# A change to a kernel

A Trainium2 kernel in Tile. Each change is traced through the code before it is run; then its result is given, and at the end why.

## The inputs

From the reference program:

~~~python
D_MODEL = 1024
BATCH = 1
SEQ = 1024
DEPTH = 2
GRID_W = 64
CTX_LEN = 256
NORM_EPS = 1e-6
ROPE_BASE = 10000.0
Q_BLOCK = 128
MLA_HEADS = 6
MLA_Q_RANK = 256
MLA_KV_RANK = 128
MLA_NOPE = 64
MLA_ROPE = 32
MLA_V = 64
MLA_WIDTH = MLA_HEADS * MLA_V
MLA_SCALE = (MLA_NOPE + MLA_ROPE) ** -0.5
SWA_HEADS = 6
SWA_KV_HEADS = 2
SWA_REP = SWA_HEADS // SWA_KV_HEADS
SWA_HEAD_DIM = 64
SWA_WINDOW = 128
SWA_WIDTH = SWA_HEADS * SWA_HEAD_DIM
SWA_SCALE = SWA_HEAD_DIM ** -0.5
CONV_CH = 256
CONV_K = 3
MIX_WIDTH = MLA_WIDTH + SWA_WIDTH + CONV_CH
IN_SPLITS = (MLA_Q_RANK, MLA_KV_RANK, MLA_ROPE, SWA_WIDTH, SWA_KV_HEADS * SWA_HEAD_DIM, SWA_KV_HEADS * SWA_HEAD_DIM, CONV_CH, CONV_CH, CONV_CH)
IN_WIDTH = sum(IN_SPLITS)
N_EXPERTS = 16
EXPERT_FF = 512
EC_CAPACITY_FACTOR = 2
N_MOD = 6
DEPTH_2 = 1
HEAD_DIM = 64
ROPE_THETA = 10000.0
F32 = jnp.float32
A_HEADS = 4
A_QK = HEAD_DIM
A_V = 2 * HEAD_DIM
A_QBLOCK = 128
B_HEADS = 4
B_DK = HEAD_DIM // 2
B_DV = HEAD_DIM
C_HEADS = 4
def setup_inputs(seed=0):
    out = dict(first_inputs(seed))
    for name, value in second_inputs(seed + 1).items():
        if name != "x":
            out[name + "_2"] = value
    return out
def setup_inputs(seed=0):
    import zlib
    import numpy as np
    out = dict(_drawn_inputs(seed))
    spreads = {}
    factors = {'norm1_g': 4.068,
     'mla_q_norm_g': 8.0,
     'mla_kv_norm_g': 8.0,
     'swa_sink': 8.0,
     'norm2_g': 4.836,
     'norm1_g_2': 7.752,
     'norm2_g_2': 4.635,
     'diff_lambda_2': 3.752,
     'diff_sub_g_2': 8.0,
     'gla_w_decay_2': 3.201,
     'gla_b_decay_2': 7.338,
     'gla_norm_g_2': 8.0,
     'na_rel_bias_2': 64.0,
     'b_router_group_2': 7.837,
     'b_router_expert_2': 8.0,
     'final_g_2': 8.946}
    for name, (base, spread) in spreads.items():
        noise = np.random.default_rng([zlib.crc32(name.encode()), seed]).standard_normal(out[name].shape)
        drawn = base * np.exp(spread * noise) if base else spread * noise
        out[name] = jnp.asarray(drawn.astype(out[name].dtype))
    for name, factor in factors.items():
        out[name] = (out[name] * factor).astype(out[name].dtype)
    return out
~~~

## The kernel

This version passes the check below. Parts that the changes do not touch are left out, as marked.

~~~python
import itertools
import math
from contextlib import ExitStack
import numpy as np
import concourse.bass as bass
import concourse.tile as tile
from concourse import mybir
from concourse.bass import ds
from concourse.masks import make_identity
F32 = mybir.dt.float32
F32R = mybir.dt.float32r
BF16 = mybir.dt.bfloat16
I32 = mybir.dt.int32
U32 = mybir.dt.uint32
AF = mybir.ActivationFunctionType
ALU = mybir.AluOpType
AX = mybir.AxisListType
PSUM = bass.MemoryType.PSUM
DRAM = bass.MemoryType.DRAM
P = 128
D = 1024
KD = D // P
# ... lines 23 to 27 left out
LT = NL // P
# ... lines 29 to 32 left out
CAP = 96
OVER = 21
LISTS = N_EXP2 + OVER
# ... lines 36 to 41 left out
def constants():
# ... lines 43 to 48 left out
    tok = np.concatenate([cos, cos, -sin, sin], -1)
# ... lines 50 to 74 left out
    oh = np.zeros((32, 64, 64))
    for d in range(31):
        oh[d] = (kc - qc) == d - 15
    start = np.clip(qc - 8, 0, 48)
    oh[31] = np.where((kc >= start) & (kc < start + 16), 0.0, MASKED)
# ... lines 80 to 92 left out
class Builder:
    def __init__(self, ctx, tc, I, C, out):
        self.ctx, self.tc, self.nc, self.I, self.C, self.out = ctx, tc, tc.nc, I, C, out
# ... lines 96 to 116 left out
    def pool(self, name, bufs=1, **kw):
# ... lines 118 to 140 left out
        V = self.nc.vector
# ... lines 142 to 153 left out
        for _ in range(3):
# ... lines 155 to 162 left out
    def columns(self, pool, psum, rows, name):
# ... lines 164 to 166 left out
        at = 0
# ... lines 168 to 190 left out
    def modulation(self, mod, ct, w, b, groups, raw, s, psum, tag="macc", hold=False):
# ... lines 192 to 209 left out
        acc, bias = [], []
# ... lines 211 to 235 left out
    def norm_all(self, order, src, rows, ht, s, raw, bank, cols, pre=None, ahead=False, given=None):
        nc = self.nc
        n = len(order)
        X, R, state = {}, {}, {}
# ... lines 240 to 269 left out
        def scales(i0):
            ss, w, two = R.pop((i0, "s"))
            r = self.rstd(s, ss[:, 0, :w], w, D, "n2" if two else "n", ss[:, 1, :w] if two else None)
            keep = s.tile([P, 2], F32, name="nr", bufs=3)
# ... lines 274 to 389 left out
    def feature_jobs(self, jobs, ht, s, ps, width=P, parts=1):
        todo = [(f, j) for f, js in jobs for j in js]
        raws, W = {}, {}
# ... lines 393 to 442 left out
        nc, I = self.nc, self.I
# ... lines 444 to 675 left out
        nc, I, d = self.nc, self.I, self.d1
# ... lines 677 to 707 left out
    def mla(self, li, full, mix, fill):
        nc, I, d = self.nc, self.I, self.d1
# ... lines 710 to 714 left out
        with self.pool("a1") as s, self.pool("a1p", space=PSUM) as ps:
# ... lines 716 to 718 left out
                return ps.tile([P, 512], F32, name="S", tag="S", bufs=4)
            fill = fill(s, bank) if fill else iter(())
            kh = [[s.tile([96, NT], F32R, name=f"kh{b}{i}") for i in range(2)] for b in range(2)]
            V = s.tile([P, TT, 6, P], F32R, name="V")
# ... lines 723 to 784 left out
            def scores(i):
                kind, h, t = U[i]
                sA = [sbank() for j in range(3 if kind == "L" else 2)]
                if kind == "L":
                    tk = slice(t * P, (t + 1) * P)
                    S = [(0, sA[0]), (512, sA[1]), (1024, sA[2][:, :256])]
# ... lines 791 to 801 left out
                else:
                    S = []
# ... lines 804 to 869 left out
            def push(i):
                kind, h, t = U[i]
                u = st[i]
                if kind == "C":
                    def run():
# ... lines 875 to 943 left out
        nc, I, d = self.nc, self.I, self.d1
# ... lines 945 to 995 left out
    def wo_prep(self, w_o, **side):
# ... lines 997 to 1000 left out
        def parts(pool, width=D, bufs=2, eng=None):
# ... lines 1002 to 1023 left out
    def swa(self, li, full, mix, xsrc):
        nc, I, d, a2 = self.nc, self.I, self.d1, self.a2t
# ... lines 1026 to 1029 left out
        with self.pool("a2") as s, self.pool("a2p", space=PSUM) as ps:
# ... lines 1031 to 1036 left out
            H = [(t, g, hh) for g in range(2) for t in q_tiles for hh in range(3)]
            st, un = {}, {}
            def scores(i):
# ... lines 1040 to 1044 left out
                S = ps.tile([P, 1024], F32, name="S", tag="S", bufs=2)
# ... lines 1046 to 1094 left out
            def sinks(i):
# ... lines 1096 to 1099 left out
                nc.scalar.activation(es, es, AF.Exp)
# ... lines 1101 to 1104 left out
            def tail(i):
# ... lines 1106 to 1114 left out
                nc.gpsimd.tensor_tensor(y, x[:, :, 0:64], v["r"].unsqueeze(2).to_broadcast([P, 3, 64]), op=ALU.mult)
                self.store(mixv[:, t, 384 + 192 * g:576 + 192 * g], y)
            n = len(H)
            extra = list(a2["later"])
# ... lines 1119 to 1155 left out
    def out_stage(self, tiles, mix_load, nt_major, group, xs, xd, h2d, router, handler, name="o", first=None, early=None, rush=True, ready=None):
# ... lines 1157 to 1162 left out
        with es:
            s = es.enter_context(self.pool(name + "s"))
            ps = es.enter_context(self.pool(name + "p", space=PSUM))
            G, X, M, MT, Y, H = {}, {}, {}, {}, {}, {}
            def bank():
                return ps.tile([P, 4, P], F32, name="tr", tag="tr", bufs=3)
            def fetch(i):
                t = tiles[i]
                x = s.tile([P, D], F32, name="x", bufs=4)
                M[i] = mix_load(s, t)
# ... lines 1173 to 1190 left out
            def mtr(i):
                m, cvt = M.pop(i)
# ... lines 1193 to 1259 left out
            if ready:
                X[0], M[0] = ready
# ... lines 1262 to 1305 left out
    def ec_route(self, dst):
        nc = self.nc
        def handler(s, lg, t, lt):
# ... lines 1309 to 1312 left out
            def b():
                nb = s.tile([P, 1], F32, name="ecnb", bufs=2)
                nc.vector.reduce_max(nb, v["l"], axis=AX.X, negate=True)
                e = v["e"] = s.tile([P, 16], F32, name="ece", bufs=2)
                den = s.tile([P, 1], F32, name="ecd", bufs=2)
                nc.scalar.activation(e, v["l"], AF.Exp, bias=nb, accum_out=den)
# ... lines 1319 to 1326 left out
    def topk_lat(self, aff, val, idx):
        nc = self.nc
        for r in range(16):
            c = slice(8 * r, 8 * r + 8)
            nc.vector.max(out=val[:, c], in_=aff)
            nc.vector.max_index(out=idx[:, c], in_max=val[:, c], in_values=aff)
            if r < 15:
                nc.vector.match_replace(out=aff, in_to_replace=val[:, c], in_values=aff, imm_value=-1.0)
            yield
    def topk_merge(self, s, val, idx, n, psum, keep):
# ... lines 1337 to 1340 left out
        tr = psum()
# ... lines 1342 to 1345 left out
        rev = psum()
        nc.tensor.matmul(rev[:, 0:32], lhsT=self.anti, rhs=both[:, :, 32:48], start=True, stop=True)
        ge = s.tile([P, 16], I32, name="tkg")
        nc.vector.tensor_tensor(ge, both[:, 0, 0:16], rev[:, 0:16], op=ALU.is_ge)
        vT = keep.tile([P, 16], F32, name="vT")
# ... lines 1351 to 1353 left out
        nc.vector.copy_predicated(pick, ge, both[:, 1, 0:16])
        iT = keep.tile([P, 16], I32, name="iT")
        nc.vector.tensor_copy(iT, pick)
        self.top = (vT, iT)
    def topk_ctx(self, aff, s, psum, keep):
        nc = self.nc
        val = s.tile([16, 32], F32, name="tcv")
        idx = s.tile([16, 32], U32, name="tci")
        for r in range(4):
            c = slice(8 * r, 8 * r + 8)
            nc.vector.max(out=val[:, c], in_=aff)
            nc.vector.max_index(out=idx[:, c], in_max=val[:, c], in_values=aff)
            if r < 3:
                nc.vector.match_replace(out=aff, in_to_replace=val[:, c], in_values=aff, imm_value=-1.0)
            yield
        both = s.tile([16, 2, 4, 32], F32, name="tcb")
        nc.vector.tensor_copy(both[:, 0], val.unsqueeze(1).to_broadcast([16, 4, 32]))
        nc.vector.tensor_copy(both[:, 1], idx.unsqueeze(1).to_broadcast([16, 4, 32]))
        tr = psum()
        nc.tensor.transpose(tr[:, 0:16], both[:, 0].rearrange("p a b -> p (a b)"), self.ident[:16, :16])
        nc.tensor.transpose(tr[:, 16:32], both[:, 1].rearrange("p a b -> p (a b)"), self.ident[:16, :16])
        vT = keep.tile([P, 16], F32, name="vTc")
# ... lines 1376 to 1378 left out
        gi = keep.tile([P, 4], I32, name="gic")
        for j in range(4):
            nc.vector.tensor_copy(gi[32 * j:32 * j + 32], rep[32 * j:32 * j + 32].rearrange("p (g j) -> p j g", j=4)[:, j, :])
        si = keep.tile([P, 16], I32, name="sic")
        nc.vector.tensor_scalar(si, rep, 4.0, self.quarter, op0=ALU.mult, op1=ALU.add)
        self.topc = (vT, gi, si)
        yield
    def gather(self, out, table, idx):
        self.got = self.nc.gpsimd.indirect_dma_start(out=out, out_offset=None, in_=table,
                                                     in_offset=bass.IndirectOffsetOnAxis(ap=idx, axis=0))
    def scatter_add(self, table, idx, in_):
        self.nc.gpsimd.indirect_dma_start(out=table, out_offset=bass.IndirectOffsetOnAxis(ap=idx, axis=0),
                                          in_=in_, in_offset=None, compute_op=ALU.add)
    def experts(self, s, ps, mats, idx, gate, xt, h2, gate_row, small=None):
        nc = self.nc
        n, m, order, R, fetch = mats.n, mats.m, mats.order, mats.R, mats.fetch
        W, XT, ACC, HID = {}, {}, {}, {}
        def split(j, half, eng=None):
# ... lines 1397 to 1405 left out
            eng.tensor_tensor(lo, r[:, c], hi.bitcast(F32), op=ALU.subtract)
            W[j, half] = (hi, lo)
# ... lines 1408 to 1428 left out
        def gu(e, kind, j, half):
            if half == 0:
                ACC[e, kind] = ps.tile([P, 512], F32, name="gu", tag="gu", bufs=3)[:m]
            acc, (hi, lo) = ACC[e, kind], W.pop((j, half))
# ... lines 1433 to 1450 left out
        def down(e, j, half):
            if half == 0:
                ACC[e] = [ps.tile([P, 512], F32, name="y", tag="y", bufs=2)[:m] for _ in range(2)]
            h, (hi, lo) = HID[e, "t"], W.pop((j, half))
# ... lines 1455 to 1460 left out
        def finish(e):
            yo = last.pop() if last else s.tile([m, D], F32, name="yo", bufs=2)
            for i in range(2):
                c = slice(512 * i, 512 * i + 512)
                nc.vector.scalar_tensor_tensor(yo[:, c], ACC[e][i], gate(e), gb[:m, c], op0=ALU.mult, op1=ALU.mult)
# ... lines 1466 to 1491 left out
        for j, (kind, e) in enumerate(order):
# ... lines 1493 to 1532 left out
    def block1_tail(self, li, xsrc, xl, xc, mod, mix, update_ctx, fill):
        nc, I = self.nc, self.I
        h2 = self.dram(f"h2_{li}", [NL, D])
        h2c = self.dram(f"h2c_{li}", [NC_, D]) if update_ctx else None
        lat = list(range(CT, TT))
        row = lambda r, i: self.mrow(mod, r, i)
        with self.pool("keep", side="right") as keep, self.pool("early", side="right") as early:
            aff = keep.tile([48, NL // 2], F32, name="aff")
            nc.gpsimd.memset(aff, -1.0)
            val = keep.tile([48, P], F32, name="tkv")
            idx = keep.tile([48, P], U32, name="tki")
            affc = keep.tile([16, NC_], F32, name="affc")
# ... lines 1545 to 1565 left out
            raws, at = [], iter(range(KD))
            def part_load():
                k = next(at, None)
# ... lines 1569 to 1574 left out
            for i, _ in enumerate(og):
# ... lines 1576 to 1583 left out
            with self.pool("mo") as s, self.pool("mop", space=PSUM) as ps:
# ... lines 1585 to 1589 left out
                run = self.experts(s, ps, mats, lambda e: self.top[1][:, e:e + 1], lambda e: self.top[0][:, e:e + 1], xl, h2, row(0, 5), small)
                bank = lambda: ps.tile([P, 4, P], F32, name="tr", tag="tr", bufs=2).rearrange("p a b -> p (a b)")
                done = itertools.count()
                def step():
# ... lines 1594 to 1601 left out
                    if k == 3:
                        next(run)
# ... lines 1604 to 1606 left out
                self.topk_merge(keep, val, idx, NL // 2, bank, keep)
                for _ in range(4):
                    step()
                next(run)
                if update_ctx:
                    for _ in self.topk_ctx(affc, keep, bank, keep):
# ... lines 1613 to 1615 left out
                next(run)
                self.mark("moe")
                for _ in run:
                    yield
    def project2(self, xsrc, mod, fill, after):
        nc, I = self.nc, self.I
        w_in = I["w_in_2"][0]
        ctx2 = I["ctx_2"][0]
        d = self.d2 = {"qa": self.dram("qa", [512, NT]), "ka": self.dram("ka", [512, NT]), "va": self.dram("va", [NT, 512]),
                       "qn": self.dram("qn", [256, NT]), "kn": self.dram("kn", [256, NT]), "vn": self.dram("vn", [NT, 256]),
                       "r": self.dram("rb", [NL, 256]), "mix": self.dram("mix2", [NL, D])}
        lat = list(range(CT, TT))
# ... lines 1628 to 1630 left out
        with es:
# ... lines 1632 to 1638 left out
            g = {"V": g_.tile([P, TT, 256], F32, name="V")}
# ... lines 1640 to 1644 left out
            def weights(c0, o0, n, room=raw):
# ... lines 1646 to 1648 left out
                return lambda eng: eng.tensor_tensor(lo, rv, hi.bitcast(F32), op=ALU.subtract)
# ... lines 1650 to 1663 left out
            for f, eng in zip(rest, (nc.vector, nc.gpsimd, nc.vector)):
# ... lines 1665 to 1667 left out
            for i, t in enumerate(order):
# ... lines 1669 to 1696 left out
            for f in (norm, fill):
                for _ in f:
                    pass
# ... lines 1700 to 1714 left out
            for i, _ in enumerate(feat):
# ... lines 1716 to 1751 left out
    def gla(self, g, gs, bank, psu):
        nc, I, C = self.nc, self.I, self.C
        V, k, q, gl = (g[n] for n in ("V", "k", "q", "gl"))
# ... lines 1755 to 1758 left out
        tri = s1.tile([P, 2, P], F32, name="tri")
        self.load(tri, C["tri"][:, 0:2, :])
# ... lines 1761 to 1764 left out
        self.load(wd[32:33, :], I["gla_b_decay_2"][0].rearrange("a n -> (a n)").unsqueeze(0))
        s = s1
        B = [s.tile([P, NT], F32, name=f"B{e}") for e in range(2)]
        S = [s.tile([P, LT, 64], F32, name=f"S{e}") for e in range(2)]
        t1 = ExitStack()
        z_ = t1.enter_context(self.pool("g2z", side="right"))
        yield
        for t0 in range(0, TT, 4):
# ... lines 1773 to 1783 left out
            nc.scalar.activation(az[:, :w], az[:, :w], AF.Exp, scale=-1.0)
# ... lines 1785 to 1787 left out
            nc.vector.tensor_tensor(zm[:, :w], zm[:, :w], az[:, :w], op=ALU.subtract)
            yield
            yield
            for e in range(2):
                acc = flat()
                for t in range(w):
                    nc.tensor.matmul(acc[:, t * P:(t + 1) * P], lhsT=zm[:, t, e * P:(e + 1) * P], rhs=tri[:, e, :], start=True, stop=True)
# ... lines 1795 to 1797 left out
        for e in range(2):
# ... lines 1799 to 1801 left out
            nc.scalar.activation(ee, end, AF.Exp)
            kt = z_.tile([P, TT, P], F32, name="kt", bufs=1)
            nc.gpsimd.tensor_tensor(kt, end.unsqueeze(2).to_broadcast([P, TT, P]), bv, op=ALU.subtract)
            yield
            nc.scalar.activation(kt, kt, AF.Exp)
# ... lines 1807 to 1816 left out
            order = list(range(TT)) if e == 0 else [1, 0] + list(range(TT - 1, CT - 1, -1))
            prev = None
            for i, t in enumerate(order[:-1]):
# ... lines 1820 to 1825 left out
                if i % 8 == 7 or i == TT - 2:
                    for j in range(i - i % 8, i + 1):
                        nxt = order[j + 1]
                        dst = S[e][:, nxt - CT, :] if nxt >= CT else z_.tile([P, 64], F32, name="sx", bufs=2)
# ... lines 1830 to 1837 left out
        t1.close()
# ... lines 1839 to 1847 left out
        H = LT // 2
        for c0 in (0, H):
            hl = slice(c0 * P, (c0 + H) * P)
            hk = slice(NC_ + c0 * P, NC_ + (c0 + H) * P)
            rt = s.tile([P, H, 256], F32, name="rt", bufs=1)
            self.load(rt, self.d2["r"][hl].rearrange("(t p) n -> p t n", p=P))
            A = s.tile([P, H, 4, P], F32, name="A", bufs=1)
            qx = []
            for e in range(2):
                x = s.tile([P, H * P], F32, name=f"qx{e}", bufs=1)
                nc.scalar.activation(x, B[e][:, hk], AF.Exp)
                nc.gpsimd.tensor_tensor(x, x, q[:, hl], op=ALU.mult)
                qx.append(x)
            rv = rt.rearrange("p t (h n) -> p (t h) n", n=64)
            nc.gpsimd.tensor_tensor(rv, rv, gg.unsqueeze(1).to_broadcast([P, 4 * H, 64]), op=ALU.mult)
# ... lines 1863 to 1871 left out
            yield from products(k[:, hk], q[:, hl], lambda a, acc: nc.vector.tensor_tensor(a, acc, d2.unsqueeze(1).to_broadcast([P, H, P]), op=ALU.mult))
            bf, bb = B[0][:, hk], B[1][:, hk]
            pend = None
            for li, b in enumerate(LEVELS):
                E = s.tile([P, 2, H * P], F32, name="E", bufs=2)
                def v(x):
                    return x.rearrange("p (g two n) -> p g two n", two=2, n=b)
                f, bk, eq, ek = v(bf), v(bb), v(E[:, 0]), v(E[:, 1])
                shape = [P, H * P // (2 * b), b]
                rf = f[:, :, 0, b - 1:b].to_broadcast(shape)
                rb = bk[:, :, 1, 0:1].to_broadcast(shape)
                nc.gpsimd.tensor_tensor(eq[:, :, 1, :], f[:, :, 1, :], rf, op=ALU.subtract)
                nc.gpsimd.tensor_tensor(eq[:, :, 0, :], bk[:, :, 0, :], rb, op=ALU.subtract)
                nc.vector.tensor_tensor(ek[:, :, 0, :], rf, f[:, :, 0, :], op=ALU.subtract)
                nc.vector.tensor_tensor(ek[:, :, 1, :], rb, bk[:, :, 1, :], op=ALU.subtract)
# ... lines 1887 to 1889 left out
                nc.scalar.activation(E, E, AF.Exp)
                nc.gpsimd.tensor_tensor(E[:, 0], E[:, 0], q[:, hl], op=ALU.mult)
                nc.vector.tensor_tensor(E[:, 1], E[:, 1], k[:, hk], op=ALU.mult)
                yield
                pend = products(E[:, 1], E[:, 0], lambda a, acc, li=li: nc.vector.copy_predicated(a, lm[:, li, :].unsqueeze(1).to_broadcast([P, H, P]), acc))
# ... lines 1895 to 1897 left out
            for h in range(4):
                hs = slice(32 * h, 32 * h + 32)
                u = flat()
                for c in range(H):
# ... lines 1902 to 1904 left out
                    for j in range(2):
                        nc.tensor.matmul(dst, lhsT=qx[j][hs, cs], rhs=S[j][hs, c0 + c, :], start=False, stop=j == 1, tile_position=(32 * h, 0))
# ... lines 1907 to 1913 left out
            nc.vector.reduce_sum(ss, sq.rearrange("p (h n) -> p h n", n=64), axis=AX.X)
# ... lines 1915 to 1917 left out
            nc.gpsimd.tensor_tensor(ov, ov, r.unsqueeze(2).to_broadcast([P, 4 * H, 64]), op=ALU.mult)
            nc.vector.tensor_tensor(o, o, rt, op=ALU.mult)
            self.store(self.d2["mix"][hl, 512:768].rearrange("(t p) n -> p t n", p=P), o)
# ... lines 1921 to 1925 left out
        nc, I = self.nc, self.I
# ... lines 1927 to 1947 left out
    def na_prep(self):
# ... lines 1949 to 1972 left out
        def split(h, kr, qr):
# ... lines 1974 to 1977 left out
            nc.gpsimd.tensor_tensor(K[1], kr, K[0].bitcast(F32), op=ALU.subtract)
            nc.gpsimd.tensor_tensor(Q[64:128], qr, Q[0:64].bitcast(F32), op=ALU.subtract)
        cur = loads(0)
        V = a["V"] = s.tile([P, TT, 256], F32, name="V")
# ... lines 1982 to 1991 left out
    def neighborhood(self, prep, fill):
# ... lines 1993 to 1995 left out
        with self.pool("nal", side="right") as s, self.pool("nap", space=PSUM) as ps:
# ... lines 1997 to 1999 left out
            def scores(i):
# ... lines 2001 to 2006 left out
                S = [ps.tile([P, 512], F32, name="S", tag="S", bufs=4) for _ in range(2)]
                K, Q = a["K"][h], a["Q"][h]
                for o, k0, w in ((S[0][:, 0:256], 0, 256), (S[0][:, 256:512], kb, 256), (S[1][:, :n - 256], kb + 256, n - 256)):
                    for j in range(2):
                        nc.tensor.matmul(o, lhsT=Q[:, tk], rhs=K[j][:, k0:k0 + w], start=j == 0, stop=j == 1)
                T = s.tile([P, 832], F32, name="T", bufs=4)
                nc.scalar.activation(T[:, 0:256], S[0][:, 0:256], AF.Copy, scale=0.125)
                nc.vector.scalar_tensor_tensor(T[:, 256:512], S[0][:, 256:512], 0.125, bm[:, 0:256], op0=ALU.mult, op1=ALU.add)
                nc.vector.scalar_tensor_tensor(T[:, 512:256 + n], S[1][:, :n - 256], 0.125, bm[:, 256:n], op0=ALU.mult, op1=ALU.add)
                nm = s.tile([P, 1], F32, name="nm", bufs=4)
                nc.vector.reduce_max(nm, T[:, :256 + n], axis=AX.X, negate=True)
                st[i] = dict(T=T, nm=nm, n=256 + n, r0=r0)
            def expo(i):
                u = st[i]
                l = s.tile([P, 1], F32, name="l", bufs=4)
                nc.scalar.activation(u["T"][:, :u["n"]], u["T"][:, :u["n"]], AF.Exp, bias=u["nm"], accum_out=l)
                u["l"] = l
            def trans(i):
                u = st[i]
                pt = u["pt"] = s.tile([P, 7, P], F32, name="pt", bufs=2)
                T = u["T"]
# ... lines 2028 to 2031 left out
                for b0, b1 in ((0, 4), (4, 6 + last)):
                    tr = ps.tile([P, 4, P], F32, name="tr", tag="tr", bufs=2)
                    for b in range(b0, b1):
                        w = min(P, u["n"] - b * P)
                        nc.tensor.transpose(tr[:w, b - b0, :], T[:, b * P:b * P + w], self.ident)
# ... lines 2037 to 2076 left out
    def diff_prep(self):
        nc, I, d = self.nc, self.I, self.d2
# ... lines 2079 to 2103 left out
            V = a["V"][h] = s.tile([P, TT, P], F32, name="V", bufs=2)
# ... lines 2105 to 2107 left out
        lam, pr = tmp[:, 0:256], tmp[:, 256:384].rearrange("p (a n) -> p a n", a=2)
# ... lines 2109 to 2116 left out
        nc.vector.tensor_tensor(pr, lv[:, :, 0, :], lv[:, :, 1, :], op=ALU.mult)
        ls = s.tile([P, 2], F32, name="ls")
        nc.vector.reduce_sum(ls, pr, axis=AX.X)
        nc.scalar.activation(ls, ls, AF.Exp)
        nlam = a["nlam"] = s.tile([P, 1], F32, name="nlam")
        nc.vector.tensor_tensor(nlam, ls[:, 1:2], ls[:, 0:1], op=ALU.subtract)
        nc.vector.tensor_scalar(nlam, nlam, -lam_init, None, op0=ALU.add)
        nc.vector.tensor_scalar(gs, gs, 1.0 - lam_init, None, op0=ALU.mult)
        for h in range(4):
# ... lines 2126 to 2131 left out
            nc.gpsimd.tensor_tensor(kl, x, kh.bitcast(F32), op=ALU.subtract)
            yield
            a["K"][h] = K = [[s.tile([P, NT], F32R, name=f"K{m}{i}", bufs=2) for i in range(2)] for m in range(2)]
            for m in range(2):
                for i, src in enumerate((kh, kl)):
# ... lines 2137 to 2141 left out
            for m in range(2):
                u, z = slice(64 * m, 64 * m + 64), slice(64 - 64 * m, 128 - 64 * m)
                nc.gpsimd.tensor_copy(Q[m][u], xq[u])
                nc.gpsimd.tensor_tensor(Q[m][z], xq[u], Q[m][u].bitcast(F32), op=ALU.subtract)
# ... lines 2146 to 2151 left out
    def diff_attention(self, prep, fill):
        nc, I = self.nc, self.I
        mix, a = self.d2["mix"], self.a4t
        with self.pool("dal") as s, self.pool("dap", space=PSUM) as ps:
# ... lines 2156 to 2159 left out
            def scores(i, m, mid=None):
# ... lines 2161 to 2163 left out
                S = [ps.tile([P, 512], F32, name="S", tag="S", bufs=5) for _ in range(3)]
                nm = s.tile([P, 3], F32, name=f"nm{m}", bufs=2)
                for c in range(3):
# ... lines 2167 to 2169 left out
                    for j in range(2):
                        nc.tensor.matmul(S[c][:, :w], lhsT=a["Q"][h][m][:, tk], rhs=a["K"][h][m][j][:, k0:k0 + w], start=j == 0, stop=j == 1)
                    nc.vector.reduce_max(nm[:, c:c + 1], S[c][:, :w], axis=AX.X, negate=True)
# ... lines 2173 to 2175 left out
                u[m] = (S, nb)
            def expo(i, m):
                u = st[i]
                S, nb = u[m]
                p = s.tile([P, NT], F32, name=f"p{m}", bufs=2)
                l = s.tile([P, 3], F32, name=f"l{m}", bufs=3)
                for c in range(3):
                    k0, w = 512 * c, 512 if c < 2 else 256
                    nc.scalar.activation(p[:, k0:k0 + w], S[c][:, :w], AF.Exp, bias=nb, scale=0.125, accum_out=l[:, c:c + 1])
                u[m] = (p, l)
            def combine(i):
# ... lines 2187 to 2189 left out
                nc.vector.reduce_sum(l[:, 0:1], l0, axis=AX.X)
                nc.vector.reduce_sum(l[:, 1:2], l1, axis=AX.X)
# ... lines 2192 to 2196 left out
            def trans(i, *parts):
                u = st[i]
                if 0 in parts:
                    u["pt"] = s.tile([P, TT, P], F32, name="pt", bufs=2)
                pt = u["pt"]
                for b0 in parts:
# ... lines 2203 to 2229 left out
            def norm(h, ts, r, w):
                os_ = O[h][0][:, ts]
                nc.gpsimd.tensor_tensor(os_, os_, r.unsqueeze(2).to_broadcast([P, w, P]), op=ALU.mult)
                nc.gpsimd.tensor_tensor(os_, os_, gs.unsqueeze(1).to_broadcast([P, w, P]), op=ALU.mult)
# ... lines 2234 to 2263 left out
                    expo(i + 1, 0)
                    scores(i + 1, 1, lambda: mid(i))
                else:
                    mid(i)
                if 0 <= i - 2 < n:
                    values(i - 2, 4, TT)
                if i + 1 < n:
                    expo(i + 1, 1)
                more(3, U[min(i + 1, n - 1)][0])
                next(fill, None)
                yield
            for f in late:
                f()
    def hier_steps(self, s, keep, LG, C_):
        nc = self.nc
        V = nc.vector
# ... lines 2280 to 2335 stand in the diff
            V.tensor_scalar(den, e2, 1.0, None, op0=ALU.add)
# ... lines 2337 to 2376 stand in the diff
        T = self.hier
        iota, tri, tok1 = C_["iota"], C_["tri"], C_["tok1"]
        pos, ex, oh = T["pos"], T["ex"], T["oh"]
        cn = psum()[:, :32]
        nc.tensor.matmul(cn, lhsT=tri[:, 3, :], rhs=T["cum"][:, LT], start=True, stop=True)
        yield
        cnt = s.tile([P, 32], F32, name="cnt")
        V.tensor_copy(cnt, cn)
        ob = s.tile([P, 33], F32, name="nov")
        V.memset(ob, 0.0)
        for j in range(1, -(-NL // CAP)):
            V.scalar_tensor_tensor(ob[:, 1:33], cnt, float(CAP) * j + 0.5, ob[:, 1:33], op0=ALU.is_gt, op1=ALU.add)
        yield
        for st in (1, 2, 4, 8, 16):
            nb = s.tile([P, 33], F32, name=f"ob{st}")
            V.tensor_copy(nb, ob)
# ... lines 2393 to 2398 left out
        pr = s.tile([P, LT, 32], F32, name="opr")
        for j in range(2):
            V.tensor_tensor(pr, oh[:, j], ob[:, 0:32].unsqueeze(1).to_broadcast([P, LT, 32]), op=ALU.mult)
            V.reduce_sum(bj, pr, axis=AX.X)
            V.tensor_tensor(bj, bj, ex[:, j], op=ALU.subtract)
            V.tensor_scalar(bj, bj, float(N_EXP2 - 1), None, op0=ALU.add)
            V.scalar_tensor_tensor(bj, pos[:, j], CAP - 0.5, bj, op0=ALU.is_gt, op1=ALU.mult)
            V.tensor_tensor(bj, bj, ex[:, j], op=ALU.add)
            V.scalar_tensor_tensor(bj, bj, float(CAP), pos[:, j], op0=ALU.mult, op1=ALU.add)
            V.tensor_copy(si[:, j], bj)
            V.tensor_scalar(pair[:, j, :, 0], tok1, -1.0, None, op0=ALU.add)
            V.tensor_copy(pair[:, j, :, 1], T["gate"][:, j])
            yield
        cmp = s.tile([P, OVER, 32], F32, name="cmp")
        V.tensor_tensor(cmp, ob[:, 1:33].unsqueeze(1).to_broadcast([P, OVER, 32]),
                        iota[:, 0:OVER].unsqueeze(2).to_broadcast([P, OVER, 32]), op=ALU.is_le)
        ov = s.tile([P, OVER], F32, name="ov")
        V.reduce_sum(ov, cmp, axis=AX.X)
        V.tensor_scalar(ov, ov, float(N_EXP2 - 1), None, op0=ALU.min)
        ove = self.ove = keep.tile([P, OVER + 1], I32, name="OVE")
# ... lines 2419 to 2421 left out
        for j in range(2):
            for t in range(LT):
                nc.gpsimd.indirect_dma_start(out=lists, out_offset=bass.IndirectOffsetOnAxis(ap=si[:, j, t:t + 1], axis=0),
                                             in_=pair[:, j, t, :], in_offset=None)
                for _ in range(3):
                    yield
    def block2_tail(self, xsrc, mod):
        nc, I, C = self.nc, self.I, self.C
        h2 = self.dram("h2b", [NL + P, D])
        x3 = self.x3 = self.dram("x3", [NL + P, D])
        lists = self.lists = self.dram("lists", [LISTS * CAP, 2])
        mix = self.d2["mix"]
        row = lambda i: self.mrow(mod, 0, i)
        keep = self.ctx.enter_context(self.pool("rk"))
        C_ = {n: keep.tile([P] + sh, F32, name="c" + n) for n, sh in (("iota", [P]), ("tri", [4, P]), ("tok1", [LT]), ("pad1", [1]))}
        up, down = I["w_expert_up_2"][0], I["w_expert_down_2"][0]
        mats = _Matrices(self, N_EXP2, CAP, lambda e: (up[e, :, 0:512], up[e, :, 512:1024], down[e]))
        mats.room(self.ctx.enter_context(self.pool("early")), 3)
# ... lines 2440 to 2463 stand in the diff
                self.load(rt[:, :, 4:36], I["w_router_expert_2"][0].rearrange("(k p) n -> p k n", p=P))
            def rows_in(s, t):
                m = s.tile([P, D], F32, name="m", bufs=2)
                self.load(m, mix[t * P:(t + 1) * P, :])
                return m, None
            rows = lambda x: (lambda t: x[t * P:(t + 1) * P, :])
            first = lambda t, x: nc.vector.scalar_tensor_tensor(x, x, self.rs2[:, t:t + 1], fg, op0=ALU.mult, op1=ALU.mult)
            og = self.out_stage(list(range(LT)), rows_in, 8,
                                lambda t: (0, row(2), row(4), row(3), I["norm2_g_2"][0]), lambda t: xsrc(t + CT), rows(x3), rows(h2),
                                (rt_load, 36), handler, "u", first, lambda: self.load(fg, self.bcast(I["final_norm_g"])))
            next(og)
            for n in C_:
                self.load(C_[n], C[n])
            init = hr.tile([CAP, OVER, 2], F32, name="init")
            self.load(init, C["list0"])
            self.store(lists[N_EXP2 * CAP:].rearrange("(b p) c -> p b c", p=CAP), init)
            zt = hr.tile([P, D], F32, name="zt")
            nc.gpsimd.memset(zt, 0.0)
            self.store(h2[NL:], zt)
            self.store(x3[NL:], zt)
            rb = keep.tile([P, 36], F32, name="rb")
            self.load(rb[:, 0:4], self.bcast(I["b_router_group_2"][0]))
            self.load(rb[:, 4:36], self.bcast(I["b_router_expert_2"][0]))
            for i, _ in enumerate(og):
                if i % 4 == 0:
                    next(run[0], None)
                    next(run[0], None)
                if i % 4 == 1 and i // 4 <= len(mats.slots):
                    with self.tc.issue_after(self.last.ins):
# ... lines 2493 to 2500 stand in the diff
            mats.room(s, 2)
            mats.fetch(len(mats.slots))
            bank = lambda: ps.tile([P, 4, P], F32, name="tr", tag="tr", bufs=2).rearrange("p a b -> p (a b)")
            over = self.hier_over(hv, keep, bank, lists, C_)
            for i, _ in enumerate(self.experts(s, ps, mats, lambda e: tok[:, e:e + 1], lambda e: gate[:, e:e + 1], x3, h2, row(5))):
                if i >= 4:
                    next(over, None)
                yield
    def overflow(self, mod):
        nc, I = self.nc, self.I
        ove = self.ove
        up, down = I["w_expert_up_2"][0], I["w_expert_down_2"][0]
        ov = self.lists[N_EXP2 * CAP:].rearrange("(b p) c -> b p c", p=CAP)
        nov = nc.values_load(ove[0:1, OVER:OVER + 1], min_val=0, max_val=OVER)
        with self.pool("of") as s, self.pool("ofp", space=PSUM) as ps, self.tc.For_i(0, nov, 1) as i:
            e = nc.values_load(ove[0:1, ds(i, 1)], engines=[mybir.EngineType.SP], min_val=0, max_val=N_EXP2 - 1)
            gb = s.tile([P, D], F32, name="gb")
            self.load(gb, self.bcast(self.mrow(mod, 0, 5)))
            rw = s.tile([CAP, 2], F32, name="rw")
            self.load(rw, ov[ds(i, 1)].rearrange("o p c -> (o p) c"))
            ti = s.tile([CAP, 1], I32, name="ti")
            nc.vector.tensor_copy(ti, rw[:, 0:1])
            xg = s.tile([CAP, D], F32, name="xg")
            self.gather(xg, self.dbg["h2b"], ti)
            def turn(src, n, name):
                pair = [s.tile([P, n, CAP], F32R, name=name + x) for x in "hl"]
                for b in range(0, n, 4):
                    tr = ps.tile([P, 4, P], F32, name="tr")
                    for q in range(4):
                        nc.tensor.transpose(tr[:, q, :CAP], src[:, (b + q) * P:(b + q + 1) * P], self.ident[:CAP, :CAP])
                    self.split(pair[0][:, b:b + 4], pair[1][:, b:b + 4], tr[:, :, :CAP])
                return pair
            def weights(w):
                k = w.shape[0] // P
# ... lines 2535 to 2538 left out
            def product(x, w, c, n, name):
                acc = ps.tile([P, 512], F32, name=name)[:CAP]
# ... lines 2541 to 2545 left out
            h = s.tile([CAP, 512], F32, name="h")
# ... lines 2547 to 2550 left out
            yo = s.tile([CAP, D], F32, name="yo")
            for m in range(2):
                c = slice(512 * m, 512 * m + 512)
                nc.vector.scalar_tensor_tensor(yo[:, c], product(hT, wd, c, 4, f"y{m}"), rw[:, 1:2], gb[:CAP, c], op0=ALU.mult, op1=ALU.mult)
            self.scatter_add(self.x3, ti, yo)
    def last_norm(self):
        nc = self.nc
        with self.pool("fn") as s:
            fg = s.tile([P, D], F32, name="fg")
            self.load(fg, self.bcast(self.I["final_g_2"]))
            X = [s.tile([P, D], F32, name=f"x{t}") for t in range(LT)]
# ... lines 2562 to 2577 left out
class _Tagged:
    def __init__(self, pool, n, tag=None):
        self.pool, self.n, self.tag = pool, n, tag
    def tile(self, shape, dtype, name=None, tag=None, **kw):
        return self.pool.tile(shape, dtype, name=name, tag=self.tag or tag, bufs=self.n)
class _Small:
    def __init__(self, b, s, ps, xc, h2c, gate, vT, gi, si):
        self.b, self.s, self.ps, self.xc, self.h2c, self.vT, self.gi, self.si = b, s, ps, xc, h2c, vT, gi, si
        self.gb = s.tile([P, 256], F32, name="gbc")
        for j in range(4):
            r = gate[256 * j:256 * j + 256]
            b.load(self.gb[32 * j:32 * j + 32], bass.AP(tensor=r.tensor, offset=r.offset, ap=[[0, 32]] + [list(x) for x in r.ap]))
        self.x, self.acc, self.hid = {}, {}, {}
        self.last = None
        self.fetch(0)
    def fetch(self, q):
        if q < 4:
            self.g = self.s.tile([P, D], F32, name="xgc", bufs=1)
            self.b.gather(self.g, self.h2c, self.gi[:, q:q + 1])
# ... lines 2597 to 2625 left out
        acc, x, w = self.acc[e], self.x[e // 4], raw.rearrange("p (k n) -> p k n", k=KD)
# ... lines 2627 to 2640 left out
        acc = self.ps.tile([P, 512], F32, name="y", tag="y", bufs=2)
# ... lines 2642 to 2651 left out
class _Matrices:
# ... lines 2653 to 2658 left out
        self.slots, self.R, self.next = [], {}, 0
    def room(self, pool, k):
        for _ in range(k):
            i = len(self.slots)
            self.slots.append(lambda i=i: pool.tile([P, 4096], F32, name=f"mraw{i}", bufs=1))
    def fetch(self, to):
        while self.next < min(to, len(self.order)):
            kind, e = self.order[self.next]
            w = self.weights(e)["GUD".index(kind)]
            r = self.R[self.next] = self.slots[self.next % len(self.slots)]()
            self.b.load(r.rearrange("p (k n) -> p k n", k=w.shape[0] // P), w.rearrange("(k p) n -> p k n", p=P))
            self.next += 1
def build(ctx, tc, I, C, out):
    E = mybir.EngineType
    with tc.manual_schedule(engines={E.PE, E.Activation, E.DVE, E.Pool}):
# ... lines 2674 to 2686 left out
        for li in range(2):
            full = li == 0
            b.mark(f"P{li}")
            for _ in b.project1(li, src, mods[li], full, modulate(0, [] if li else [0], hold=True), modulate(li, [1, 2])):
                pass
            b.mark(f"MLA{li}")
            for _ in b.mla(li, full, mix, b.na_table if li else None):
                pass
            b.mark(f"SWA{li}")
            for _ in b.swa(li, full, mix, src):
                pass
            b.mark(f"out{li}")
            for _ in b.block1_tail(li, src, xl[li], xc, mods[li], mix, full, b.modulation_part(*ada[li + 1], 0)):
                pass
# ... lines 2701 to 2705 left out
        pr = na()
        for _ in b.project2(src, mods[2], modulate(2, [1, 2]), pr):
            pass
# ... lines 2709 to 2716 left out
        for _ in b.neighborhood(pr, f):
            pass
        for _ in f:
            pass
        b.a3.close()
        b.mark("diff")
        for _ in b.diff_attention(dp, b.wo_prep(I["w_out_2"][0], side="right")):
            pass
        b.a4.close()
        b.mark("out2")
        for _ in b.block2_tail(src, mods[2]):
            pass
# ... lines 2729 to 2738 left out
def kernel(**inputs):
# ... lines 2740 to 2742 left out
    arrays, I, C = {}, {}, {}
    for name in _INS:
        a = np.ascontiguousarray(inputs[name])
        arrays["in_" + name] = a
        I[name] = nc.dram_tensor("in_" + name, a.shape, mybir.dt.from_np(a.dtype), kind="ExternalInput").ap()
    for name, a in constants().items():
        arrays["const_" + name] = a
        C[name] = nc.dram_tensor("const_" + name, a.shape, mybir.dt.from_np(a.dtype), kind="ExternalInput").ap()
# ... lines 2751 to 2755 left out
~~~

## The check

Each version is built for the chip and then run in the instruction-level simulator with its race detector on. The run must end, and the outputs must be finite and agree with the reference within bounds. A version can fail by a data race, a semaphore race, a deadlock, NaN or inf, wrong values, a read of memory that it has not written, or a refusal by the build. The simulator fills memory that was never written with NaN and refuses most reads of bytes that still belong to an earlier tile. Tile gives a tile its slot at its first write; tiles of one tag take their slots in the order in which the code first writes them, while other ready work may be reordered; a deadlock over slots is found when the kernel is built. The race detector takes semaphore waits and drains, with what follows from them, as order. Queue order serves between TensorE's matmuls and transposes, except in the row-tile case below; on another engine it does not order a compute instruction's write after an earlier compute instruction's read, whatever the distance. It also counts as data races, when nothing orders them, two engines on one PSUM bank and 32-partition quadrant, reads included; two matmuls from different row tiles of one tiling mode into one bank and quadrant; and two Pool instructions in which different Q7 cores both read or both write the same 16 partitions, the cores being counted from each operand's start partition. A wait on an engine's compute instruction covers its earlier compute instructions. Most reads of SBUF or PSUM bytes last written under another tensor's name are refused, padding included.

## Change 1, to the kernel above

~~~diff
--- before.py
+++ after.py
@@ -2280,56 +2280,56 @@
         iota, tri, tok1 = C_["iota"], C_["tri"], C_["tok1"]
         T = self.hier = {n: keep.tile([P] + sh, F32, name="h" + n) for n, sh in
                          (("pos", [2, LT]), ("gate", [2, LT]), ("ex", [2, LT]), ("oh", [2, LT, 32]), ("cum", [LT + 1, 32]))}
-        T["list"] = keep.tile([CAP, 64], F32, name="hlist")
         V.memset(T["cum"][:, 0], 0.0)
+        V.memset(LG[:, :, 4:8], -3e38)
         def batch(t0, t1):
             n = t1 - t0
             ts = slice(t0, t1)
             L = LG[:, ts]
-            def tl(shape, name):
-                return s.tile([P] + shape, F32, name=name)
-            def bc(a, m):
-                return a.unsqueeze(2).to_broadcast([P, n, m])
-            def io(m):
-                return iota[:, :m].unsqueeze(1).to_broadcast([P, n, m])
-            def first_max(x, m, name):
-                mx, ix, eq, oh = tl([n], name + "m"), tl([n], name + "x"), tl([n, m], name + "e"), tl([n, m], name + "o")
-                V.reduce_max(mx, x, axis=AX.X)
-                V.tensor_tensor(eq, x, bc(mx, m), op=ALU.is_equal)
-                V.scalar_tensor_tensor(eq, eq, -100.0, io(m), op0=ALU.mult, op1=ALU.add)
-                V.tensor_reduce(ix, eq, axis=AX.X, op=ALU.min)
-                V.tensor_scalar(ix, ix, 100.0, None, op0=ALU.add)
-                V.tensor_tensor(oh, io(m), bc(ix, m), op=ALU.is_equal)
-                return mx, ix, oh
-            g = L[:, :, 0:4]
-            gm, gi, goh = first_max(g, 4, "g")
-            yield
-            ge = tl([n, 4], "ge")
-            V.tensor_tensor(ge, g, bc(gm, 4), op=ALU.subtract)
-            nc.scalar.activation(ge, ge, AF.Exp)
-            le = L[:, :, 4:36].rearrange("p t (g e) -> p t g e", g=4)
+            def tl(shape, name, dt=F32):
+                return s.tile([P, LT // 2] + shape[1:], dt, name=name)[:, :n]
+            def io(m, *dims):
+                x = iota[:, :m]
+                for _ in dims:
+                    x = x.unsqueeze(1)
+                return x.to_broadcast([P, *dims, m])
+            def best(x, name):
+                v, i, f = tl([n, 8], name + "v"), tl([n, 8], name + "i", U32), tl([n, 8], name + "f")
+                for t in range(n):
+                    V.max(out=v[:, t], in_=x[:, t])
+                for t in range(n):
+                    V.max_index(out=i[:, t], in_max=v[:, t], in_values=x[:, t])
+                V.tensor_copy(f, i)
+                return v, f
+            gv, gi = best(L[:, :, 0:8], "g")
+            goh = tl([n, 4], "go")
+            V.tensor_tensor(goh, io(4, n), gi[:, :, 0:1].to_broadcast([P, n, 4]), op=ALU.is_equal)
+            yield
+            le = L[:, :, 8:40].rearrange("p t (g e) -> p t g e", g=4)
             pk, sel = tl([n, 4, 8], "pk"), tl([n, 8], "sel")
             for t in range(n):
                 V.tensor_tensor(pk[:, t], le[:, t], goh[:, t].unsqueeze(2).to_broadcast([P, 4, 8]), op=ALU.mult)
-            yield
+            ge = tl([n, 4], "ge")
+            V.tensor_tensor(ge, L[:, :, 0:4], gv[:, :, 0:1].to_broadcast([P, n, 4]), op=ALU.subtract)
+            nc.scalar.activation(ge, ge, AF.Exp)
             V.tensor_reduce(sel, pk.rearrange("p t g e -> p t e g"), axis=AX.X, op=ALU.add)
-            v1, i1, oh1 = first_max(sel, 8, "a")
-            yield
-            V.scalar_tensor_tensor(sel, oh1, -1e38, sel, op0=ALU.mult, op1=ALU.add)
-            v2, i2, _ = first_max(sel, 8, "b")
+            yield
+            ev, ei = best(sel, "e")
             e2 = tl([n], "e2")
-            V.tensor_tensor(e2, v2, v1, op=ALU.subtract)
+            V.tensor_tensor(e2, ev[:, :, 1], ev[:, :, 0], op=ALU.subtract)
             nc.scalar.activation(e2, e2, AF.Exp)
             yield
             ex, oh, gate = T["ex"][:, :, ts], T["oh"][:, :, ts], T["gate"][:, :, ts]
-            for j, i in enumerate((i1, i2)):
-                V.scalar_tensor_tensor(ex[:, j], gi, 8.0, i, op0=ALU.mult, op1=ALU.add)
-                V.tensor_tensor(oh[:, j], io(32), bc(ex[:, j], 32), op=ALU.is_equal)
-            M = tl([n, 32], "M")
+            for j in range(2):
+                V.scalar_tensor_tensor(ex[:, j], gi[:, :, 0], 8.0, ei[:, :, j], op0=ALU.mult, op1=ALU.add)
+            for j in range(2):
+                V.tensor_tensor(oh[:, j], io(32, n), ex[:, j].unsqueeze(2).to_broadcast([P, n, 32]), op=ALU.is_equal)
+            M = s.tile([P, n, 32], F32, name=f"M{t0}")
             V.tensor_tensor(M, oh[:, 0], oh[:, 1], op=ALU.add)
             cum = T["cum"]
             for t in range(n):
                 V.tensor_tensor(cum[:, t0 + t + 1], cum[:, t0 + t], M[:, t], op=ALU.add)
+            T["M", t0] = M
             yield
             pg, den = tl([n], "pg"), tl([n], "den")
             V.reduce_sum(pg, ge, axis=AX.X)
@@ -2337,40 +2337,39 @@
             V.tensor_tensor(den, den, pg, op=ALU.mult)
             V.reciprocal(gate[:, 0], den)
             V.tensor_tensor(gate[:, 1], gate[:, 0], e2, op=ALU.mult)
-            T["M", t0] = M
-            yield
-        def lists(s, psum):
-            at, acc = psum()[:, :32 * LT].rearrange("p (t e) -> p t e", t=LT), psum()[:CAP, :64]
-            n = LT // 2
-            for t0 in (0, n):
-                nc.tensor.matmul(at[:, t0:t0 + n], lhsT=tri[:, 2, :], rhs=T["M", t0], start=True, stop=False)
-                nc.tensor.matmul(at[:, t0:t0 + n], lhsT=tri[:, 3, :], rhs=T["cum"][:, t0:t0 + n], start=False, stop=True)
-            W = s.tile([P, 2, LT, 2, 32], F32, name="W")
-            S = s.tile([P, 2, LT, CAP], F32, name="S")
-            pr = s.tile([P, LT, 32], F32, name="pr")
-            def bc(a, m):
-                return a.unsqueeze(2).to_broadcast([P, LT, m])
-            oh, pos = T["oh"], T["pos"]
+            yield
+        def lists(s, t0, t1, at, acc):
+            n = t1 - t0
+            nc.tensor.matmul(at, lhsT=tri[:, 2, :], rhs=T["M", t0], start=True, stop=False)
+            nc.tensor.matmul(at, lhsT=tri[:, 3, :], rhs=T["cum"][:, t0:t1], start=False, stop=True)
+            pr, S = s.tile([P, 2, n, 32], F32, name=f"pr{t0}"), s.tile([P, 2, n, CAP], F32, name=f"S{t0}")
+            W = s.tile([P, 2, n, 2, 32], F32, name=f"W{t0}")
+            oh, pos, gate = (T[x][:, :, t0:t1] for x in ("oh", "pos", "gate"))
             for j in range(2):
-                for c, x in ((0, tok1), (1, T["gate"][:, j])):
-                    nc.gpsimd.tensor_tensor(W[:, j, :, c], oh[:, j], bc(x, 32), op=ALU.mult)
+                for c, x in ((0, tok1[:, t0:t1]), (1, gate[:, j])):
+                    nc.gpsimd.tensor_tensor(W[:, j, :, c], oh[:, j], x.unsqueeze(2).to_broadcast([P, n, 32]), op=ALU.mult)
             for j in range(2):
-                V.tensor_tensor(pr, at, oh[:, j], op=ALU.mult)
-                V.reduce_sum(pos[:, j], pr, axis=AX.X)
-                V.tensor_tensor(S[:, j], iota[:, :CAP].unsqueeze(1).to_broadcast([P, LT, CAP]), bc(pos[:, j], CAP), op=ALU.is_equal)
-                for t in range(LT):
-                    nc.tensor.matmul(acc, lhsT=S[:, j, t], rhs=W[:, j, t].rearrange("p a e -> p (a e)"), start=j + t == 0, stop=j == 1 and t == LT - 1)
-            V.tensor_copy(T["list"], acc)
+                V.tensor_tensor(pr[:, j], at, oh[:, j], op=ALU.mult)
+            for j in range(2):
+                V.reduce_sum(pos[:, j], pr[:, j], axis=AX.X)
+            for j in range(2):
+                V.tensor_tensor(S[:, j], iota[:, :CAP].unsqueeze(1).to_broadcast([P, n, CAP]),
+                                pos[:, j].unsqueeze(2).to_broadcast([P, n, CAP]), op=ALU.is_equal)
+            for j in range(2):
+                for t in range(n):
+                    nc.tensor.matmul(acc, lhsT=S[:, j, t], rhs=W[:, j, t].rearrange("p a e -> p (a e)"),
+                                     start=t0 + j + t == 0, stop=j == 1 and t1 == LT and t == n - 1)
         return batch, lists
-    def hier_lists(self, keep, pad1):
+    def hier_lists(self, keep, acc, pad1):
         V = self.nc.vector
-        li = self.hier["list"]
         e = keep.tile([CAP, 32], F32, name="hempty")
-        V.tensor_scalar(e, li[:, 0:32], 0.0, pad1[:CAP], op0=ALU.is_equal, op1=ALU.mult)
-        V.scalar_tensor_tensor(e, li[:, 0:32], -1.0, e, op0=ALU.add, op1=ALU.add)
+        V.tensor_scalar(e, acc[:, 0:32], 0.0, pad1[:CAP], op0=ALU.is_equal, op1=ALU.mult)
+        V.scalar_tensor_tensor(e, acc[:, 0:32], -1.0, e, op0=ALU.add, op1=ALU.add)
         tok = keep.tile([CAP, 32], I32, name="htok")
         V.tensor_copy(tok, e)
-        return tok, li[:, 32:64]
+        gate = keep.tile([CAP, 32], F32, name="hgate")
+        V.tensor_copy(gate, acc[:, 32:64])
+        return tok, gate
     def hier_over(self, s, keep, psum, lists, C_):
         nc = self.nc
         V = nc.vector
@@ -2440,24 +2439,23 @@
         with self.pool("hr", side="right") as hr:
             fg = hr.tile([P, D], F32, name="fg2")
             stack = self.stacked(36, keep)
-            LG = keep.tile([P, LT, 36], F32, name="LG")
+            LG = keep.tile([P, LT, 40], F32, name="LG")
             batch, make = self.hier_steps(hr, keep, LG, C_)
             run = [iter(())]
+            parts = [0, LT // 2, LT - 1, LT]
             def handler(s, lg, t, lt):
                 v = {}
                 def a():
                     v["l"] = lg()[:, :36]
                     nc.tensor.matmul(v["l"], lhsT=lt[:72], rhs=stack, start=True, stop=True)
                 def b():
-                    nc.vector.tensor_tensor(LG[:, t, :], v["l"], rb, op=ALU.add)
+                    nc.vector.tensor_tensor(LG[:, t, 0:4], v["l"][:, 0:4], rb[:, 0:4], op=ALU.add)
+                    nc.vector.tensor_tensor(LG[:, t, 8:40], v["l"][:, 4:36], rb[:, 4:36], op=ALU.add)
                 def c():
-                    if t == LT // 2 - 1:
-                        run[0] = batch(0, LT // 2)
-                    if t == LT - 1:
+                    if t + 1 in parts[1:]:
                         for _ in run[0]:
                             pass
-                        for _ in batch(LT // 2, LT):
-                            pass
+                        run[0] = batch(parts[parts.index(t + 1) - 1], t + 1)
                 return a, b, c
             def rt_load(rt):
                 self.load(rt[:, :, 0:4], I["w_router_group_2"][0].rearrange("(k p) n -> p k n", p=P))
@@ -2493,8 +2491,13 @@
                         mats.fetch(i // 4)
                 yield
             with self.pool("hl", side="right") as hl, self.pool("hp", space=PSUM) as hp:
-                make(hl, lambda: hp.tile([P, 512], F32, name="l", tag="l", bufs=2))
-            tok, gate = self.hier_lists(keep, C_["pad1"])
+                acc = hp.tile([CAP, 64], F32, name="lists")
+                for t0, t1 in zip(parts, parts[1:]):
+                    if t1 == LT:
+                        for _ in run[0]:
+                            pass
+                    make(hl, t0, t1, hp.tile([P, t1 - t0, 32], F32, name=f"at{t0}"), acc)
+                tok, gate = self.hier_lists(keep, acc, C_["pad1"])
         self.os.close()
         self.mark("moe")
         with self.pool("m2") as s, self.pool("m2p", space=PSUM) as ps, self.pool("ho", side="right") as hv:
~~~

### Trace

1. The hunks, in order.
- `hier_steps` head: drops `T["list"]`, adds `V.memset(LG[:, :, 4:8], -3e38)`.
- `batch`: `tl` allocates `[P, LT // 2] + shape[1:]` and slices `[:, :n]`. `best` (`V.max`, `V.max_index`) replaces `first_max`. Expert logits move to columns 8:40. `M` gets the name `M{t0}`.
- `lists`: works per range `t0:t1`, takes PSUM tiles `at` and `acc`, and allocates `pr{t0}`, `S{t0}`, `W{t0}`. The `start` and `stop` flags span three calls.
- `hier_lists`: reads `acc` in PSUM directly and adds `hgate` in `keep`.
- `block2_tail`: `LG` widens to 40 columns. `parts` cuts three batches. `b()` makes two adds. `c()` drains the previous batch and creates the next.
- Tail: `acc` named "lists", tiles `at{t0}` in pool `hp`, last batch drained inside the loop.

2. Constants. `LT = NL // P` is partly left out. `SEQ = 1024` gives LT = 8, and `CT, TT` = 2, 10 agrees with the 1280 keys of `expo` (512+512+256). So `parts` = [0, 4, 7, 8], and the batches are (0,4), (4,7), (7,8) with n = 4, 3, 1.

3. Who writes `LG` before `best` reads columns 0:8? The memset fills 4:8 for all t at the `hier_steps` call. `b()` for tile t writes 0:4 and 8:40. `c()` creates a batch at t = 3, 6, 7. The old code also created batches in `c()` after the `b()` writes, and the generator body runs later still. All 40 columns are written under the name `LG`. The value -3e38 is finite in fp32, and `ge` takes only `L[:, :, 0:4]`, so the pad never reaches `Exp`. The two adds have one PSUM input each.

4. `tl` shapes. `tl([n, 8])` gives `[P, 4, 8][:, :n]`. `tl([n])` gives `[P, 4][:, :n]`. `tl([n, 4, 8])` gives `[P, 4, 4, 8][:, :n]`. With n at most 4 no slice leaves its tile. Every read goes through the same `:n` view that was written, so rows n to 3 of a reused slot are never read.

5. Tags: does a new name collide? `best` makes gv, gi, gf, ev, ei, ef. The others are go, pk, sel, ge, e2, pg, den. The name `ge` comes only from `tl([n, 4], "ge")`, so all thirteen are distinct. Each tag has one slot, taken once per batch. `c()` runs `for _ in run[0]: pass` before it creates the next batch, and batch (7,8) is drained in the tail loop after (4,7) ended at t = 7. Each earlier tile's readers are written before the next tile's first write. `M0`, `M4`, `M7` are separate tags, so the late reads in `lists` hold no slot that a batch needs. No slot cycle forms.

6. `best` on VectorE. `V.max(out=v[:, t], in_=x[:, t])` takes `[P, 8]` and writes 8 values. `max_index` writes U32, as `block1_tail` declares `idx`. `V.tensor_copy(f, i)` converts indices 0 to 7 exactly. With real logits above -3e38, `gi[:, :, 0]` lies in 0 to 3. The four equal pad values affect only index slots 4 to 7, which are copied but unused. The Trainium skill does not give a minimum input width for `max`; the width of 8 equals the number of results. The reads after writes on one engine (`max` then `max_index`, four, three or one instruction apart) act on pool tiles, for which Tile places the waits.

7. Routing values. `sel` sums `pk` over g, selecting the chosen group's 8 logits. `ev[:, :, 0]` and `ev[:, :, 1]` are the top two, and `e2 = exp(v2 - v1)` as before. `ex = 8 * gi + ei` lies in 0 to 31. `io(4, n)` unsqueezes once and broadcasts to `[P, n, 4]`, matching `goh`. `cum[:, t0 + t + 1]` runs 1 to 4, 5 to 7, then 8, each reading the row just written, with row 0 from the memset. An exact tie of two fp32 logits is the only case that could differ.

8. `at` per call. Shapes are `[P, 4, 32]`, `[P, 3, 32]`, `[P, 1, 32]`: 128, 96 and 32 columns. `rhs=T["M", t0]` is `[P, n, 32]` and `T["cum"][:, t0:t1]` has the same shape. Each pair opens with `start=True` and closes with `stop=True`. VectorE then reads `at` as its single PSUM input.

9. Can the `start=True` on `at4` or `at7` clear the bits of the open `acc` group? The Trainium skill, "PSUM — Partial Sum Buffer", states that a first matmul clears the bits over the whole bank of its output, and only that bank. The tiles are named lists, at0, at4 and at7: four tags, each padded to a bank, and live tiles do not share one. `acc` keeps its bits. The pool grows from two banks to four. What `out_stage` still holds at that point is left out. Its pools sit under `with es:`, and the loop over `og` has exhausted the generator before `hp` opens.

10. Flags on `acc`. `start=t0 + j + t == 0` is true only at t0 = 0, j = 0, t = 0. `stop` is true only at t1 = 8, j = 1, t = 0 (n = 1). The counts are 8 + 6 + 2 = 16 matmuls, as before. The same PSUM page states that matmuls start and complete in program order. Nothing reads `acc` before the last one. The lhsT `[128, 96]` and rhs `[128, 64]` give `[96, 64]`, three quadrants, all written by the first matmul.

11. Writers before `make`. For (0,4) and (4,7), `oh`, `gate`, `M` and `cum[:, 1:7]` come from batches finished by the time `c()` creates the next one; row 0 is the memset's. For (7,8), `if t1 == LT` drains batch (7,8) first. That batch allocates from `hr`, still open, and reads `LG[:, 7]` in `keep`. While `og` runs, `next(run[0], None)` may advance an earlier batch early, which step 3 already covers. `pos[:, :, t0:t1]` covers all 8 columns for `hier_over`, and `cum[:, LT]` is written by the last batch.

12. `W` on GpSimd. Operands `oh`, `tok1` and `gate` are SBUF tiles starting at partition 0, so each core keeps its own partitions. The four writes per call hit disjoint `[j, c]` slices. `W[:, j, t].rearrange("p a e -> p (a e)")` is contiguous over 64 elements.

13. `hier_lists` is now inside the `hp` block, so `acc` is live. Three VectorE reads take `acc`, each as the only PSUM tensor input; `pad1[:CAP]` is an SBUF pointer scalar. Only VectorE reads that bank, after the last matmul. `hgate` is written whole before `experts` reads `gate[:, e:e + 1]`.

14. Space. `hl` had W 4096 + S 6144 + pr 1024 bytes; it now has 4096 + 6144 + 2048. `LG` grows by 128 bytes. In `hr`, `M` goes from 512 to 1024 bytes, and the `first_max` tiles are gone. `hlist` (256) gives way to `hgate` (128). Growth is under 2 KiB, and the total cannot be formed from the printed lines.

15. Weighing. No step reached a fault. The riskiest new access is the `acc` group left open across the `start=True` matmuls into `at4` and `at7`. It is closed by `hp.tile([P, t1 - t0, 32], F32, name=f"at{t0}")`, which gives each its own bank. Lesser risks are the small SBUF growth and the unseen handler order in `out_stage`. The forecast is a pass.

Verdict before the run: it passes the check (chance of passing: 80 in 100).

### Result

The version deadlocked.

~~~text
DeadlockException: Deadlock detected!
Tile mraw0_34275 (needed by I-34276, InstDMACopy from kernel.py::120) is waiting for a slot of tag 'mraw0' (without tag= or offset=, a tile's tag is its name) of pool 'early' (bufs=1); all of that tag's slots are held by mraw0_32990.
Tile mraw1_34277 (needed by I-34278, InstDMACopy from kernel.py::120) is waiting for a slot of tag 'mraw1' (without tag= or offset=, a tile's tag is its name) of pool 'early' (bufs=1); all of that tag's slots are held by mraw1_33130.
Tile mraw2_34335 (needed by I-34336, InstDMACopy from kernel.py::120) is waiting for a slot of tag 'mraw2' (without tag= or offset=, a tile's tag is its name) of pool 'early' (bufs=1); all of that tag's slots are held by mraw2_33272.
Tile hgate_34184 (needed by I-34185, InstTensorCopy from kernel.py::2371) is waiting for a slot of tag 'hgate' (without tag= or offset=, a tile's tag is its name) of pool 'rk' (bufs=1); all of that tag's slots are held by hgate_32792.
Tile xg_34295 (needed by I-34298, InstDMACopy from kernel.py::1387) is waiting for a slot of tag 'xg' (without tag= or offset=, a tile's tag is its name) of pool 'm2' (bufs=3); all of that tag's slots are held by xg_34206, xg_34207, xg_34208.
Tile mraw3_34381 (needed by I-34382, InstDMACopy from kernel.py::120) is waiting for a slot of tag 'mraw3' (without tag= or offset=, a tile's tag is its name) of pool 'm2' (bufs=1); all of that tag's slots are held by mraw3_34199.
Tile mraw4_34436 (needed by I-34437, InstDMACopy from kernel.py::120) is waiting for a slot of tag 'mraw4' (without tag= or offset=, a tile's tag is its name) of pool 'm2' (bufs=1); all of that tag's slots are held by mraw4_34201.
If the tiles on a line above must be live at the same time, raise bufs= for their tag or give some of them another tag.
  line 2755, in kernel: with tile.TileContext(nc) as tc, ExitStack() as ctx:
~~~

## Trying a fix

The message says that `hgate_34184`, needed by the InstTensorCopy of line 2371, waits for the one slot of tag `hgate` in pool `rk`, held by `hgate_32792`. `block2_tail` opens `rk` as `keep`. The head of `hier_steps` names its tiles `"h" + n`, so `T["gate"]` is already `hgate` there. The change added a second `hgate` in `hier_lists`. Its copy needs the slot, yet `hier_over`, written later, still reads `T["gate"][:, j]` on the same engine, whose written order `tc.manual_schedule` keeps, so the release can never come first. The `mraw` and `xg` waits likely follow from the VectorE work stuck behind that copy. Both tiles must be live, so the new one needs its own tag. Another name gives it one; `htok` and `hempty` meet no name among `hpos`, `hgate`, `hex`, `hoh`, `hcum`.

~~~diff
--- before.py
+++ after.py
@@ -2368,5 +2368,5 @@
         tok = keep.tile([CAP, 32], I32, name="htok")
         V.tensor_copy(tok, e)
-        gate = keep.tile([CAP, 32], F32, name="hgate")
+        gate = keep.tile([CAP, 32], F32, name="hlistgate")
         V.tensor_copy(gate, acc[:, 32:64])
         return tok, gate
~~~

With tag `hlistgate` the copy out of `acc` takes a free slot, and `T["gate"]` keeps its own until `hier_over` has read it. The other printed tags of pool `rk` stay distinct. The separate slot costs 32 fp32 values, 128 bytes per partition, less than the dropped `hlist` took. A fault hidden by the build stop, such as one in the narrow `max` calls or the four-bank pool, remains the main risk. A pass is likely. Chance of passing: 88 in 100.

The patched version was refused by the build.

~~~text
ValueError: Not enough space for pool "us" with 76.09375 kb per partition, max_allocated=0 in MemoryType.SB. There was 76.03125 kb per partition left
  Pool allocated at kernel.py:1164
  line 2755, in kernel: with tile.TileContext(nc) as tc, ExitStack() as ctx:
~~~

### A second try, on top of the first

The first try removed the deadlock over `hgate`; the new message is a space fault which that shared tag hid. Pool `us` needs 76.09375 kb and 76.03125 kb are left: 0.0625 kb, 64 bytes, too few. `out_stage` opens `us` under name `"u"` while `rk`, passed as `keep`, is open. The separate tag gave `rk` another 32 fp32 columns, 128 bytes, on top of the wider `LG` and the `M{t0}` tiles in `hr`. A repair can take at least 64 bytes out of what lives beside `us`. `hempty` is such a tile: 128 bytes in `rk`, read only until `V.tensor_copy(tok, e)`. `hier_lists` now runs inside `hl`, opened after the loop over `og`, so `hempty` can live there. `tok` and `gate` must stay in `keep` for `experts`.

~~~diff
--- before.py
+++ after.py
@@ -2361,7 +2361,7 @@
                                      start=t0 + j + t == 0, stop=j == 1 and t1 == LT and t == n - 1)
         return batch, lists
-    def hier_lists(self, keep, acc, pad1):
+    def hier_lists(self, s, keep, acc, pad1):
         V = self.nc.vector
-        e = keep.tile([CAP, 32], F32, name="hempty")
+        e = s.tile([CAP, 32], F32, name="hempty")
         V.tensor_scalar(e, acc[:, 0:32], 0.0, pad1[:CAP], op0=ALU.is_equal, op1=ALU.mult)
         V.scalar_tensor_tensor(e, acc[:, 0:32], -1.0, e, op0=ALU.add, op1=ALU.add)
@@ -2498,5 +2498,5 @@
                             pass
                     make(hl, t0, t1, hp.tile([P, t1 - t0, 32], F32, name=f"at{t0}"), acc)
-                tok, gate = self.hier_lists(keep, acc, C_["pad1"])
+                tok, gate = self.hier_lists(hl, keep, acc, C_["pad1"])
         self.os.close()
         self.mark("moe")
~~~

Moving `hempty` returns 128 bytes, or 0.125 kb, so 76.15625 kb stand against the 76.09375 kb of `us`, and `rk` is back at its size in the version that reached the deadlock report. `hl` grows from 12288 to 12416 bytes after `us` has likely closed, where room is ample. Tile orders the reuse of its bytes after the last read of `hempty`. A race or value fault, never yet reached by a run, is the remaining risk. Chance of passing: 88 in 100.

The patched version passed the check.

The run confirms the separate tag together with the move of `hempty`; the patched version was not run on a chip. It cures both build faults, and the printed code shows no overlap or part of the change given up. Try 2's "another 32 fp32 columns, 128 bytes" is false: the shared slot was already 128 bytes, so separation added the 64 of `T["gate"]`. The 128 bytes that try 1 names as its cost are likewise the size of the new slot, not the growth of the pool. Nor is `rk` "back at its size": it is 64 bytes smaller. That `us` has closed before `hl` opens is seen in the printed `with es:` and the loop over `og`, and the roughly 76 kb of the message is then room enough for `hl`.

## Why change 1 failed

The rule that decides the deadlock is in its message: without `tag=` or `offset=`, a tile's tag is its name. Before the change the list tile in `keep` was `hlist`, which matches no name built from `"h" + n`.

The second rule is that a pool must fit beside those still open. The two `hgate` tiles had shared one slot, and undoing that used 64 bytes more than `us` could spare.

On a chip. The build stops while the instructions are being ordered, so no program exists and nothing reaches a chip.

The trace in hindsight. Step 5 asked "does a new name collide?" but listed only the thirteen `tl` names and `M0`, `M4`, `M7`, all in `hr`. It never tested `hgate`, a new name in `keep`, although step 1 had recorded it. "No slot cycle forms" was thus checked for `hr` alone, and it is false for the kernel.

Step 13 closed with "`hgate` is written whole before `experts` reads", assuming the copy gets a slot. Expanding `name="h" + n` gives `hgate`, and the printed `hier_over` reads `T["gate"]` afterwards.

Step 14 treats `hgate` as a new 128-byte tile. As written it shared the tag of the 64-byte `T["gate"]` and raised that slot to 128 bytes. The step rightly left the total open, and the space fault came from there: `us` fitted with nothing to spare until the tags were separated. Step 15 said "No step reached a fault" and forecast a pass, which the missed tag makes wrong. It ranked the open `acc` group as the main risk; the patched version passes with those flags unchanged.

To carry over. When a change adds a named tile to a long-lived pool with one slot per tag, expand every name built by concatenation in that pool and compare it with the new name. On a match, find the older tile's last reader and check whether it is written after the new tile's first write. When separating the tags, count the bytes that the shared slot had hidden. Where they do not fit, a tile that is needed only briefly can move to a pool that is open at a less crowded time.
